# A change to a kernel

A Trainium2 kernel in Tile for eight cores. Each change is traced through the code before it is run; then its result is given, and at the end why.

## The inputs

From the reference program:

~~~python
D_MODEL = 1024
BATCH = 1
SEQ = 256
DEPTH = 2
N_A_LAYERS = DEPTH // 2
N_B_LAYERS = DEPTH - N_A_LAYERS
CONV_WIDTH = 3
FFN_HIDDEN = -(-8 * D_MODEL // (3 * 256)) * 256
N_HEADS = 16
N_KV_GROUPS = 4
HEADS_PER_GROUP = N_HEADS // N_KV_GROUPS
HEAD_DIM = 64
L_CMP = 32
D_CMP = 16
L_SLC = 64
N_SEL = 16
WINDOW = 512
CMP_HIDDEN = 256
Q_BLOCK = 64
N_KV_SETS = 6
RMS_EPS = 1e-5
NEG_INF = -1e30
FORCE_BONUS = 1e4
kernel_name = "yoco_shortconv_nsa_hybrid"
_drawn_inputs = setup_float32
def setup_float32(seed: int = 0) -> dict:
    key = jax.random.key(0)
    ks = jax.random.split(key, 24)
    def w(k, shape, fan_in):
        return jax.random.normal(k, shape, jnp.float32) * (fan_in ** -0.5)
    def gain(k, shape):
        return 1.0 + 0.02 * jax.random.normal(k, shape, jnp.float32)
    D, F = D_MODEL, FFN_HIDDEN
    kv_w = N_KV_GROUPS * HEAD_DIM
    qg_w = N_HEADS * HEAD_DIM + 3 * N_HEADS
    return {
        "x": jax.random.normal(ks[0], (BATCH, SEQ, D), jnp.float32),
        "a_norm": gain(ks[1], (N_A_LAYERS, D)),
        "a_w_in": w(ks[2], (N_A_LAYERS, D, 3 * D), D),
        "a_conv": w(ks[3], (N_A_LAYERS, CONV_WIDTH, D), CONV_WIDTH),
        "a_w_out": w(ks[4], (N_A_LAYERS, D, D), D),
        "kv_norm": gain(ks[5], (D,)),
        "w_kv": w(ks[6], (D, N_KV_SETS * kv_w), D),
        "cmp_pe_k": 0.02 * jax.random.normal(ks[7], (L_CMP, HEAD_DIM), jnp.float32),
        "cmp_w1_k": w(ks[8], (L_CMP * HEAD_DIM, CMP_HIDDEN), L_CMP * HEAD_DIM),
        "cmp_w2_k": w(ks[9], (CMP_HIDDEN, HEAD_DIM), CMP_HIDDEN),
        "cmp_pe_v": 0.02 * jax.random.normal(ks[10], (L_CMP, HEAD_DIM), jnp.float32),
        "cmp_w1_v": w(ks[11], (L_CMP * HEAD_DIM, CMP_HIDDEN), L_CMP * HEAD_DIM),
        "cmp_w2_v": w(ks[12], (CMP_HIDDEN, HEAD_DIM), CMP_HIDDEN),
        "b_norm": gain(ks[13], (N_B_LAYERS, D)),
        "b_w_qg": w(ks[14], (N_B_LAYERS, D, qg_w), D),
        "b_w_o": w(ks[15], (N_B_LAYERS, N_HEADS * HEAD_DIM, D), N_HEADS * HEAD_DIM),
        "f_norm": gain(ks[16], (DEPTH, D)),
        "f_w_gu": w(ks[17], (DEPTH, D, 2 * F), D),
        "f_w_down": w(ks[18], (DEPTH, F, D), F),
        "final_norm": gain(ks[19], (D,)),
    }
def setup_float32(seed=0):
    import zlib
    import numpy as np
    out = dict(_drawn_inputs(seed))
    spreads = {}
    factors = {'kv_norm': 8.0,
     'cmp_pe_k': 26.177,
     'cmp_pe_v': 64.0,
     'b_norm': 8.0,
     'f_norm': 3.616,
     'final_norm': 8.043}
    for name, (base, spread) in spreads.items():
        noise = np.random.default_rng([zlib.crc32(name.encode()), seed]).standard_normal(out[name].shape)
        drawn = base * np.exp(spread * noise) if base else spread * noise
        out[name] = __import__('jax').numpy.asarray(drawn.astype(out[name].dtype))
    for name, factor in factors.items():
        out[name] = (out[name] * factor).astype(out[name].dtype)
    return out
def setup_inputs():
    return {k: jnp.asarray(v).astype(jnp.bfloat16) for k, v in setup_float32(0).items()}
~~~

## The kernel

This version passes the check below. Parts that the changes do not touch are left out, as marked.

~~~python
import numpy as np
import ml_dtypes
from concourse import mybir
import concourse.bass as bass
F32 = mybir.dt.float32
F16 = mybir.dt.float16
BF = mybir.dt.bfloat16
I32 = mybir.dt.int32
AF = mybir.ActivationFunctionType
ALU = mybir.AluOpType
AX = mybir.AxisListType
ALL8 = ("core_a", "core_b", "hbm")
T = 128
FH = 352
# ... lines 15 to 26 left out
def _consts(nc):
# ... lines 28 to 36 left out
    cbf = np.concatenate([mask, mask.T, cm, cmt], 1).astype(ml_dtypes.bfloat16)
    q = (np.arange(64)[:, None] % 16 == np.arange(64)[None, :] % 16).astype(np.float32)
    rv = (np.arange(128) >= 31).astype(np.float32)[:, None]
    c32 = np.concatenate([np.concatenate([q, np.zeros((64, 64))], 0), rv], 1).astype(np.float32)
# ... lines 41 to 54 left out
def kernel(tc, ins, outs):
    nc = tc.nc
    V, S, G, PE, SY = nc.vector, nc.scalar, nc.gpsimd, nc.tensor, nc.sync
    out = outs[0]
    pid = nc.sync.partition_id()
    deye, d16, did, dbf, d32, dqa, dka = _consts(nc)
    H = range(2)
    with tc.sbuf_pool(name="w", bufs=1) as wp, tc.sbuf_pool(name="wk", bufs=2) as wk, \
            tc.psum_pool(name="mm", bufs=6) as pm, tc.psum_pool(name="tp", bufs=2) as pt, \
            tc.manual_schedule():
        def mm(name="mm"):
            return pm.tile([128, 512], F32, name=name, tag="mm")
        def tp(name="tp"):
            return pt.tile([128, 1024], F16, name=name, tag="tp")
        def sb(name, shape, dt=F16):
            return wp.tile(shape, dt, name=name)
        def tmp(name, shape, dt=F32):
            return wk.tile(shape, dt, name=name, tag=name)
        def bt(ap, shape):
            return ap.unsqueeze(len(ap.shape)).to_broadcast(shape)
        flight = []
        def dep(i, on):
            tc.add_manual_dep(i.ins, on.ins.name, mybir.DependencyInfo(
                mybir.DependencyClass.Sync, mybir.DependencyReason.DATA), reason="load window")
        def load(out_, in_, gated=True, after=None):
            i = SY.dma_start(out=out_, in_=in_)
            if after is not None:
                dep(i, after)
            if gated:
                if len(flight) >= 4:
                    tc.add_manual_dep(i.ins, flight[-4].ins.name, mybir.DependencyInfo(
                        mybir.DependencyClass.Sync, mybir.DependencyReason.DATA), reason="bounded queue")
                flight.append(i)
            return i
        xt = [sb(f"xt{h}", [128, 1024], BF) for h in H]
        eyeb = sb("eyeb", [128, 128], BF)
        ga8 = sb("ga8", [8, 128], BF)
        gst = sb("gst", [7, 128], BF)
        identbf = eyeb[:]
        SY.dma_start(out=xt[0][:], in_=ins["x"][0, 0:T, :])
        S.dma_start(out=eyeb[:], in_=deye[:, :])
        S.dma_start(out=ga8[:], in_=ins["a_norm"][0].rearrange("(j p) -> j p", p=128))
        S.dma_start(out=xt[1][:], in_=ins["x"][0, T:2 * T, :])
        dumb = sb("dumb", [128, 512], BF)
# ... lines 99 to 101 left out
        onesb = sb("onesb", [128, 1], BF)
        V.memset(onesb[:], 1.0)
        kvr = sb("kvr", [128, 2, 16, 18])
        G.memset(kvr[:], 0.0)
        vt = [sb(f"vt{h}", [128, 2, 65]) for h in H]
        vc = sb("vc", [15, 65])
        for t in vt:
            G.memset(t[:, :, 64:65], 1.0)
        G.memset(vc[:, 64:65], 1.0)
        def warm(n, cols=512):
            for _ in range(n):
                d = mm("warm")
                PE.matmul(d[:, 0:cols], dumb[:, 0:128], dumb[:, 0:cols], start=True, stop=True)
        wview = ins["a_w_in"][0].rearrange("(k p) (t c) -> p k t c", p=128, t=3)
        win = [sb(f"win{t}", [128, 8, 128], BF) for t in range(3)]
        def load_win(t):
            for k in (0, 4):
                load(win[t][:, k:k + 4, :], wview[:, k:k + 4, t, bass.ds(pid * 128, 128)])
        load_win(1)
        load(gst[0:3, :], ins["a_conv"][0], False)
# ... lines 122 to 127 stand in the diff
        id16 = sb("id16", [128, 128])
        ident16 = id16[:]
        xown = sb("xown", [128, 2, 128], BF)
        load(xown[:], ins["x"][0].rearrange("(h p) c -> p h c", p=128)[:, :, bass.ds(pid * 128, 128)])
        wout = sb("wout", [128, 8, 128], BF)
# ... lines 133 to 153 stand in the diff
        kT = sb("kT", [66, 2, 256])
# ... lines 155 to 173 stand in the diff
        def load_rest(after):
            load_w1(1, after)
            for i, n in enumerate("kv"):
                load(w2[i][:], ins[f"cmp_w2_{n}"].rearrange("(k p) c -> p k c", p=128), False)
            load(wo[:], ins["b_w_o"][0].rearrange("(p j) c -> p j c", j=8))
            load_gu(1)
            load_dn(1)
            load(pmat[:, bass.ds(pid * 128, 128)], did[:, :], False)
            load(c16[:], d16[:, :])
# ... lines 183 to 202 stand in the diff
            return dg
        bu_all = [sb(f"bu_all{h}", [128, 8, T]) for h in H]
        o_all = [sb(f"o_all{h}", [128, 8, T]) for h in H]
        hg_all = [[sb(f"hg_all{i}{h}", [128, 8, T]) for h in H] for i in range(3)]
        ss_all = [[sb(f"ss_all{i}{h}", [128, 8, 1], F32) for h in H] for i in range(3)]
        p_all = [sb(f"p_all{h}", [128, 8, T]) for h in H]
        f_all = [sb(f"f_all{h}", [128, 1024]) for h in H]
        y_all = [sb(f"y_all{h}", [64, 8, 256], BF) for h in H]
        wka = sb("wka", [128, 8, 256])
        wkb = sb("wkb", [128, 8, 262])
        shared = [t[:] for t in (*bu_all, *o_all, *hg_all[0], *hg_all[1], *hg_all[2], *ss_all[0], *ss_all[1], *ss_all[2], *p_all, *f_all, *y_all, wka, wkb)]
        with tc.collective(replica_groups=[list(range(8))], shared_outs=shared, sems=len(shared)) as cc:
            sems = iter(cc.sems)
            def send(dst, src, **kw):
                s = next(sems)
                inc = cc.remote_dma_broadcast_einops(dst, src, remote_sem=s, **kw)
                cc.wait_inc(s, inc, acquire=[dst])
            AG = "R p f -> S p R f"
# ... lines 221 to 227 stand in the diff
            gA = sb("gA", [128, 8], F32)
            V.tensor_copy(out=gA[:], in_=gap[:, 0:8])
            xps = []
            for h in H:
                ps = tp("xps").bitcast(BF)
                for k in range(8):
                    PE.transpose(ps[:, k * 128:(k + 1) * 128], xt[h][:, k * 128:(k + 1) * 128], identbf)
                xps.append(ps)
# ... lines 236 to 253 stand in the diff
            cv = sb("cv", [128, 2 + 256])
            V.memset(cv[:, 0:2], 0.0)
# ... lines 256 to 268 stand in the diff
                PE.matmul(pr[:, h * T:(h + 1) * T], ones32[:], dg0[h][:], start=True, stop=True)
            r2b = sb("r2b", [128, 256], F32)
# ... lines 271 to 279 stand in the diff
                PE.matmul(pu_[:, 0:256], cvd[:, j, :], cv[:, j:j + 256], start=j == 0, stop=j == 2)
            bb = sb("bb", [128, 256], F32)
            V.tensor_mul(out=bb[:], in0=pcv[0][:, 0:256], in1=rb0[:])
            for h in H:
                bu = sb(f"bu{h}", [128, T])
                V.tensor_mul(out=bu[:], in0=pu_[:, h * T:(h + 1) * T], in1=bb[:, h * T:(h + 1) * T])
                send(bu_all[h][:], bu[:], **AGX)
            warm(3)
            hgs = [[sb(f"hg{i}{h}", [128, T]) for h in H] for i in range(3)]
# ... lines 289 to 321 stand in the diff
                V.tensor_copy(out=kvr[:, i, 0:16:2, 16], in_=ps[:, 0:8])
                V.tensor_copy(out=kvr[:, i, 0:16:2, 17], in_=ps[:, 8:16])
            KS = ((0, 128), (1, 128), (2, 96))
            def ffn(l, i, down, first=None, mid=None, last=None):
                pg, pu, act, actT = [], [], [None] * 2, [None] * 2
# ... lines 327 to 350 stand in the diff
                    for k, n in KS:
# ... lines 352 to 400 stand in the diff
                for r in range(8):
# ... lines 402 to 410 stand in the diff
                x = hg_all[1][h]
                first = None
                if 0 in js:
                    pj[h], pv[h] = mm("pj"), mm("pv")
                for j in js:
                    o, w = ((256, wka[:, :, 0:128]), (128, wka[:, :, 128:256]), (0, wkb[:, :, 0:128]), (None, None))[j]
                    for k in range(8):
                        if j < 3:
                            m_ = PE.matmul(pj[h][:, o:o + T], w[:, k, :], x[:, k, :], start=k == 0, stop=k == 7)
                        else:
                            m_ = PE.matmul(pv[h][:, 0:134], x[:, k, :], wkb[:, k, 128:262], start=k == 0, stop=k == 7)
                        first = first or m_
                return first
            r, rt, rb1 = [None] * 2, [None] * 2, [None] * 2
            dg1 = [None] * 2
            def rstd_row(h):
                pr = mm("pr")
                PE.matmul(pr[:, 0:T], ones32[:], dg1[h][:], start=True, stop=True)
# ... lines 429 to 435 stand in the diff
            def evac_kvr(h):
                n0 = 8 * h
                raw = pj[h][:, 256:384].rearrange("p (n m) -> p m n", m=16)
                rm = rb1[h][:].rearrange("p (n m) -> p m n", m=16)
                for i in range(2):
                    p = slice(64 * i, 64 * i + 64)
                    V.tensor_mul(out=kvr[0:64, i, :, n0:n0 + 8], in0=raw[p], in1=rm[p])
                S.copy(out=kvr[64:128, :, 0:15, n0:n0 + 8], in_=kvr[0:64, :, 1:16, n0:n0 + 8])
                S.copy(out=kvr[64:128, :, 15, 7 * h:7 * h + 7 + h], in_=kvr[0:64, :, 0, n0 + 1 - h:n0 + 8])
            def evac_qk(h):
                t0 = h * T
                for b in range(2):
                    V.tensor_mul(out=kT[0:64, b, t0:t0 + T], in0=pj[h][64 * b:64 * b + 64, 128:256], in1=rb1[h][64 * b:64 * b + 64, :])
                for hd in range(2):
                    V.scalar_tensor_tensor(out=qT[h][0:64, hd, :], in0=pj[h][64 * hd:64 * hd + 64, 0:128], scalar=0.125,
                                           in1=rb1[h][64 * hd:64 * hd + 64, :], op0=ALU.mult, op1=ALU.mult)
            def evac_v(h):
                gate[h] = sb(f"gate{h}", [128, 6], F32)
                S.activation(out=gate[h][:], in_=pv[h][:, 128:134], func=AF.Tanh, scale=r[h][:, 0:1])
                S.activation(out=vt[h][:, :, 0:64], in_=pv[h][:, 0:128].rearrange("p (a b) -> p a b", a=2), func=AF.Copy, scale=rt[h][:, 0:1])
            def fix_gate(h):
                V.tensor_scalar(out=gate[h][:], in0=gate[h][:], scalar1=0.5, scalar2=0.5, op0=ALU.mult, op1=ALU.add)
                if h == 0:
                    V.tensor_scalar_mul(out=gate[h][:, 0:6:3], in0=gate[h][:, 0:6:3], scalar1=c32[:, 64:65])
            def bc(ap, n):
                return ap.unsqueeze(1).to_broadcast([ap.shape[0], n, ap.shape[1]])
            nm, st, ET, po, so, pso = [None] * 2, [None] * 2, [None] * 2, [None] * 2, [None] * 2, [None] * 2
            sc = [None] * 2
            def scores(h):
                if h == 0:
                    s = mm("s")
                    for hd in range(2):
                        PE.matmul(s[:, 256 * hd:256 * hd + 256], qT[0][:, hd, :], kT[:, :, 0:T], start=hd == 0, stop=False)
                    PE.matmul(s[:].rearrange("p (u k) -> p u k", u=4), identbf, bc(mask, 4), start=False, stop=True)
                    sc[h] = [s]
                else:
                    sc[h] = []
                    for hd in range(2):
                        s = mm("s")
                        PE.matmul(s[:], qT[1][:, hd, :], kT[:, :, :], start=True, stop=False)
                        PE.matmul(s[:].rearrange("p (b k) -> p b k", b=2)[:, :, T:2 * T], identbf, bc(mask, 2), start=False, stop=True)
                        sc[h].append(s)
            def maxima(h, hd=0):
                if hd == 0:
                    nm[h] = sb(f"nm{h}", [128, 4], BF)
                n = 4 >> h
                V.tensor_reduce(out=nm[h][:, 2 * hd:2 * hd + n], in_=sc[h][hd][:].rearrange("p (u k) -> p u k", u=n), axis=AX.X, op=ALU.max, negate=True)
            def scoresT(h):
                st[h] = []
                for kt in range(h + 1):
                    s = mm("st")
                    for b in range(2):
                        PE.matmul(s[:, 256 * b:256 * b + 256], kT[:, b, kt * T:(kt + 1) * T], qT[h][:], start=b == 0, stop=False)
                    if kt == h:
                        PE.matmul(s[:].rearrange("p (u k) -> p u k", u=4), identbf, bc(maskT, 4), start=False, stop=False)
                    st[h].append(s)
            def softmax(h):
                ET[h] = sb(f"ET{h}", [128, h + 1, 512])
                for kt in range(h + 1):
                    for b in range(2):
                        for hd in range(2):
                            o = 256 * b + 128 * hd
                            PE.matmul(st[h][kt][:, o:o + T], nm[h][:, 2 * hd + b:2 * hd + b + 1].to_broadcast([128, T]), identbf, start=False, stop=b == 1 and hd == 1)
                    S.activation(out=ET[h][:, kt, :], in_=st[h][kt][:], func=AF.Exp)
            def pv_main(h):
                po[h] = mm("po")
                for hd in range(2):
                    for b in range(2):
                        o = 65 * (3 * hd + 1 + b)
                        for kt in range(h + 1):
                            PE.matmul(po[h][:, o:o + 65], ET[h][:, kt, 256 * b + 128 * hd:256 * b + 128 * hd + T], vt[kt][:, b, :],
                                      start=kt == 0, stop=kt == h)
            def weigh(h, lo, hi):
                w = tmp(f"w{lo}", [128, 2, 3])
                pov = po[h][:, 0:390].rearrange("p (a b c) -> p a b c", a=2, b=3)
                gv = gate[h][:].rearrange("p (a b) -> p a b", a=2)
                V.reciprocal(out=w[:, :, lo:hi], in_=pov[:, :, lo:hi, 64])
                if lo == 0:
                    for hd in range(2):
                        V.tensor_scalar(out=so[h][:, 0, hd, :], in0=pov[:, hd, 0, 0:64], scalar1=w[:, hd, 0:1], scalar2=gv[:, hd, 0:1], op0=ALU.mult, op1=ALU.mult)
                else:
                    V.tensor_mul(out=w[:, :, lo:hi], in0=w[:, :, lo:hi], in1=gv[:, :, lo:hi])
                    V.tensor_mul(out=so[h][:, lo:hi, :, :].rearrange("p b a d -> p a b d"), in0=pov[:, :, lo:hi, 0:64], in1=bt(w[:, :, lo:hi], [128, 2, hi - lo, 64]))
# ... lines 519 to 584 stand in the diff
                          bc(cbf[0:15, 286 + T * h:286 + T * h + T], 2), start=False, stop=False)
            for h in H:
                for hd in range(2):
                    u = 2 * h + hd
                    PE.matmul(sct[0:15, u * T:(u + 1) * T], nmc[:, u:u + 1].to_broadcast([128, 15]), identbf, start=False, stop=u == 3)
# ... lines 590 to 618 stand in the diff
                S.activation(out=sqt[:], in_=ones32[:, 0:1], func=AF.Sqrt)
            epst = sb("epst", [64, 1], F32)
# ... lines 621 to 626 stand in the diff
                sqf = tmp("sqf", [64, 256])
                ssf = tmp("ssf", [64, 1])
                S.activation(out=sqf[:], in_=pf[0:64, 0:256], func=AF.Square, accum_out=ssf[:, 0:1])
                yg = tmp("yg", [64, 256])
                V.tensor_mul(out=yg[:], in0=pf[0:64, 0:256], in1=gfin[:])
                pq = mm("pq")
                PE.matmul(pq[0:64, 0:1], c32[0:64, 0:64], ssf[:], start=True, stop=True)
                rf = tmp("rf", [64, 1])
                S.activation(out=rf[:], in_=pq[0:64, 0:1], func=AF.Sqrt, scale=1.0 / 1024, bias=epst[:, 0:1])
                V.reciprocal(out=rf[:], in_=rf[:])
                yo = sb(f"yo{h}", [64, 256], BF)
                V.tensor_scalar_mul(out=yo[:], in0=yg[:], scalar1=rf[:, 0:1])
                send(y_all[h][:], yo[:], repeat=AG)
            for h in H:
                for j in range(4):
                    eng = SY if j % 2 == 0 else S
                    eng.dma_start(out=out[0, h * T:(h + 1) * T, 256 * j:256 * j + 256].rearrange("(r q) c -> q r c", r=8),
                                  in_=y_all[h][16 * j:16 * j + 16, :, :])
~~~

## The check

Each version is built for the chip and then run in the instruction-level simulator with its race detector on. The run must end, and the outputs must be finite and agree with the reference within bounds. A version can fail by a data race, a semaphore race, a deadlock, NaN or inf, wrong values, a read of memory that it has not written, or a refusal by the build. The simulator fills memory that was never written with NaN and refuses most reads of bytes that still belong to an earlier tile. Tile gives a tile its slot at its first write; tiles of one tag take their slots in the order in which the code first writes them, while other ready work may be reordered; a deadlock over slots is found when the kernel is built.

## Change 1, to the kernel above

~~~diff
--- before.py
+++ after.py
@@ -122,6 +122,9 @@
         load(gst[3:5, :], ins["f_norm"][:, :], False)
         load(gst[5:6, :], ins["kv_norm"][:].unsqueeze(0), False)
         load(gst[6:7, :], ins["b_norm"][:, :], False)
+        pe = [sb(f"pe{i}", [16, 128], BF) for i in range(2)]
+        for i, n in enumerate("kv"):
+            load(pe[i][:], ins[f"cmp_pe_{n}"].rearrange("(a b) d -> a (b d)", b=2), False)
         load_win(2)
         load_win(0)
         c16 = sb("c16", [128, 112])
@@ -133,21 +136,18 @@
         load(wout[:], ins["a_w_out"][0].rearrange("(p j) c -> p j c", j=8))
         wgu = [sb(f"wgu{l}", [128, 8, 2, FH], BF) for l in range(2)]
         wdn = [sb(f"wdn{l}", [128, 3, 1024], BF) for l in range(2)]
-        def load_gu(l):
+        def load_gu(l, which=(0, 1, 2, 3), after=None):
             gv = ins["f_w_gu"][l].rearrange("(k p) (t c) -> p k t c", p=128, t=2)
-            for k0 in (0, 4):
-                for t in range(2):
-                    load(wgu[l][:, k0:k0 + 4, t, :], gv[:, k0:k0 + 4, t, bass.ds(pid * FH, FH)])
+            for w in which:
+                t, k0 = w // 2, 4 * (w % 2)
+                load(wgu[l][:, k0:k0 + 4, t, :], gv[:, k0:k0 + 4, t, bass.ds(pid * FH, FH)], after=after)
         def load_dn(l):
             for k in range(2):
                 load(wdn[l][:, k, :], ins["f_w_down"][l, 128 * k:128 * k + 128, :])
             load(wdn[l][0:96, 2, :], ins["f_w_down"][l, 256:352, :])
-        load_gu(0)
+        load_gu(0, (0,))
         wkvr = sb("wkvr", [128, 6, 4, 64], BF)
-        load(wkvr[:], ins["w_kv"].rearrange("p (t g d) -> p t g d", t=6, g=4))
         wqgr = sb("wqgr", [128, 1072], BF)
-        load(wqgr[:], ins["b_w_qg"][0])
-        load_dn(0)
         cbf = sb("cbf", [128, 542], BF)
         c32 = sb("c32", [128, 65], F32)
         qT = [sb(f"qT{h}", [66, 2, 128]) for h in H]
@@ -155,19 +155,21 @@
         kcT = sb("kcT", [66, 15])
         w1 = [sb(f"w1{i}", [128, 16, 256], BF) for i in range(2)]
         w2 = [sb(f"w2{i}", [128, 2, 64], BF) for i in range(2)]
-        pe = [sb(f"pe{i}", [16, 128], BF) for i in range(2)]
         wo = sb("wo", [128, 8, 128], BF)
         pmat = sb("pmat", [128, 1024])
         gfin = sb("gfin", [64, 256], BF)
         G.memset(pmat[:], 0.0)
-        for h in H:
-            load(qT[h][64:66, :, :].rearrange("p a b -> p (a b)"), dqa[:, bass.ds(pid, 1), :].rearrange("a o b -> a (o b)"), False)
-        load(kT[64:66, :, :].rearrange("p a b -> p (a b)"), dka[:, 0:512], False)
-        load(kcT[64:66, :], dka[:, 512:527], False)
-        for i, n in enumerate("kv"):
-            load(pe[i][:], ins[f"cmp_pe_{n}"].rearrange("(a b) d -> a (b d)", b=2), False)
-        load(cbf[:], dbf[:, :])
-        load(c32[:], d32[:, :], False)
+        def load_mid(after):
+            load_gu(0, (2, 3), after)
+            load(wkvr[:], ins["w_kv"].rearrange("p (t g d) -> p t g d", t=6, g=4))
+            load(wqgr[:], ins["b_w_qg"][0])
+            load_dn(0)
+            for h in H:
+                load(qT[h][64:66, :, :].rearrange("p a b -> p (a b)"), dqa[:, bass.ds(pid, 1), :].rearrange("a o b -> a (o b)"), False)
+            load(kT[64:66, :, :].rearrange("p a b -> p (a b)"), dka[:, 0:512], False)
+            load(kcT[64:66, :], dka[:, 512:527], False)
+            load(cbf[:], dbf[:, :])
+            load(c32[:], d32[:, :], False)
         def load_w1(i, after):
             for q in range(4):
                 load(w1[i][:, 4 * q:4 * q + 4, :], ins[f"cmp_w1_{'kv'[i]}"][512 * q:512 * q + 512, :].rearrange("(k p) c -> p k c", p=128), after=after)
@@ -183,20 +185,22 @@
             for j in range(4):
                 load(gfin[16 * j:16 * j + 16, :], ins["final_norm"][256 * j:256 * j + 256].unsqueeze(0).to_broadcast([16, 256]), False)
         mask, maskT = cbf[:, 0:128], cbf[:, 128:256]
-        def rsqrt16(vs, name):
-            rs = [sb(f"{name}r{i}", [128, 1], F32) for i in range(len(vs))]
-            a = [tmp(f"ra{i}", [128, 1]) for i in range(len(vs))]
-            y = [tmp(f"ry{i}", [128, 1]) for i in range(len(vs))]
-            for i, v in enumerate(vs):
-                V.tensor_scalar(out=a[i][:].bitcast(I32), in0=v.bitcast(I32), scalar1=1, scalar2=None, op0=ALU.arith_shift_right)
-            for i, v in enumerate(vs):
-                V.tensor_scalar(out=y[i][:].bitcast(I32), in0=a[i][:].bitcast(I32), scalar1=-1.0, scalar2=float(0x5f3759df), op0=ALU.mult, op1=ALU.add)
-            for c, o in ((-3.0, y), (-12.0, rs)):
-                for i, v in enumerate(vs):
-                    V.scalar_tensor_tensor(out=a[i][:], in0=y[i][:], scalar=v, in1=y[i][:], op0=ALU.mult, op1=ALU.mult)
-                for i, v in enumerate(vs):
-                    V.scalar_tensor_tensor(out=o[i][:], in0=a[i][:], scalar=c, in1=y[i][:], op0=ALU.add, op1=ALU.mult)
-            return rs
+        def rsqrt16(v, name):
+            o = sb(f"{name}r", [128, 1], F32)
+            a = sb(f"{name}a", [128, 1], F32)
+            y = sb(f"{name}y", [128, 1], F32)
+            steps = [lambda: V.tensor_scalar(out=a[:].bitcast(I32), in0=v.bitcast(I32), scalar1=1, scalar2=None, op0=ALU.arith_shift_right),
+                     lambda: V.tensor_scalar(out=y[:].bitcast(I32), in0=a[:].bitcast(I32), scalar1=-1.0, scalar2=float(0x5f3759df),
+                                             op0=ALU.mult, op1=ALU.add)]
+            for c, d in ((-3.0, y), (-12.0, o)):
+                steps.append(lambda: V.scalar_tensor_tensor(out=a[:], in0=y[:], scalar=v, in1=y[:], op0=ALU.mult, op1=ALU.mult))
+                steps.append(lambda c=c, d=d: V.scalar_tensor_tensor(out=d[:], in0=a[:], scalar=c, in1=y[:], op0=ALU.add, op1=ALU.mult))
+            return o, steps
+        def run(*lists):
+            for i in range(max(len(l) for l in lists)):
+                for l in lists:
+                    if i < len(l):
+                        l[i]()
         def spread(r, name):
             dg = tmp("dg", [128, 128])
             V.tensor_scalar(out=dg[:], in0=ident16, scalar1=r[:, 0:1], scalar2=2.0, op0=ALU.mult, op1=ALU.mult)
@@ -221,7 +225,7 @@
             AGX = dict(repeat="R (q j) t -> S (R q) j t", sizes={"j": 8})
             A2A = "R p S t -> S p R t"
             warm(6)
-            xT = sb("xT", [128, 8, 256])
+            xT = sb("xT", [128, 2, 8, T])
             ss0 = sb("ss0", [128, 2], F32)
             gap = mm("gap").bitcast(BF)
             PE.transpose(gap[:, 0:8], ga8[:], eyeb[0:8, 0:8])
@@ -236,18 +240,22 @@
             for h in H:
                 scr = tmp("scr", [128, 1024], BF)
                 S.activation(out=scr[:], in_=xt[h][:], func=AF.Square, accum_out=ss0[:, h:h + 1])
-            for h, a, n in ((0, 0, 4), (1, 0, 4), (0, 4, 4)):
-                V.tensor_mul(out=xT[:, a:a + n, h * T:(h + 1) * T], in0=xps[h][:, a * 128:(a + n) * 128].rearrange("p (k t) -> p k t", k=n),
+            gps = mm("gps").bitcast(BF)
+            PE.transpose(gps[:, 0:7], gst[0:7, :], eyeb[0:7, 0:7])
+            for h, a, n in ((0, 0, 4), (0, 4, 4), (1, 0, 4)):
+                V.tensor_mul(out=xT[:, h, a:a + n, :], in0=xps[h][:, a * 128:(a + n) * 128].rearrange("p (k t) -> p k t", k=n),
                              in1=bt(gA[:, a:a + n], [128, n, T]))
             for k in range(4, 8):
-                S.activation(out=xT[:, k, T:2 * T], in_=xps[1][:, k * 128:(k + 1) * 128], func=AF.Copy, scale=gA[:, k:k + 1])
+                S.activation(out=xT[:, 1, k, :], in_=xps[1][:, k * 128:(k + 1) * 128], func=AF.Copy, scale=gA[:, k:k + 1])
             warm(3)
             S.copy(out=ident16, in_=identbf)
             v0 = sb("v0", [128, 2], F32)
             V.tensor_scalar_add(out=v0[:], in0=ss0[:], scalar1=1024 * 1e-5)
-            r0 = rsqrt16([v0[:, 0:1], v0[:, 1:2]], "r0")
-            dg0 = [spread(r0[h], "") for h in H]
+            r0 = [rsqrt16(v0[:, h:h + 1], f"r0{h}") for h in H]
+            run(r0[0][1], r0[1][1])
+            dg0 = [spread(r0[h][0], "") for h in H]
             gT = sb("gT", [128, 7], F32)
+            V.tensor_copy(out=gT[:], in_=gps[:, 0:7])
             FG = [gT[:, 3:4], gT[:, 4:5]]
             GK, GB = gT[:, 5:6], gT[:, 6:7]
             cvd = sb("cvd", [128, 3, 128], BF)
@@ -256,13 +264,8 @@
             pcv = [mm(f"pcv{t}") for t in range(3)]
             def inproj(t):
                 for k in range(8):
-                    PE.matmul(pcv[t][:, 0:256], win[t][:, k, :], xT[:, k, :], start=k == 0, stop=k == 7)
+                    PE.matmul(pcv[t][:, 0:256], win[t][:, k, :], xT[:, :, k, :], start=k == 0, stop=k == 7)
             inproj(1)
-            gps = mm("gps").bitcast(BF)
-            PE.transpose(gps[:, 0:7], gst[0:7, :], eyeb[0:7, 0:7])
-            V.tensor_copy(out=gT[:], in_=gps[:, 0:7])
-            for j in range(3):
-                S.activation(out=cvd[:, j, :], in_=identbf, func=AF.Copy, scale=gT[:, j:j + 1])
             inproj(2)
             pr = mm("pr")
             for h in H:
@@ -271,9 +274,12 @@
             S.activation(out=r2b[:], in_=pr[:, 0:256], func=AF.Square)
             rb0 = sb("rb0", [128, 256], F32)
             S.copy(out=rb0[:], in_=pr[:, 0:256])
+            for j in range(3):
+                S.activation(out=cvd[:, j, :], in_=identbf, func=AF.Copy, scale=gT[:, j:j + 1])
             csb = sb("csb", [128, 256], F32)
             V.tensor_mul(out=csb[:], in0=pcv[1][:, 0:256], in1=r2b[:])
-            V.tensor_mul(out=cv[:, 2:258], in0=pcv[2][:, 0:256], in1=csb[:])
+            cv_ = V.tensor_mul(out=cv[:, 2:258], in0=pcv[2][:, 0:256], in1=csb[:])
+            load_gu(0, (1,), cv_)
             inproj(0)
             pu_ = mm("pconv")
             for j in range(3):
@@ -289,33 +295,39 @@
             hr = [[sb(f"hr{i}{h}", [128, T]) for h in H] for i in range(3)]
             hr[1] = hgs[1]
             ssb = [[sb(f"ssb{i}{h}", [128, 1], F32) for h in H] for i in range(3)]
-            def part_ss(i, h, src):
+            def square(src):
                 sq = tmp("sq", [128, T], BF)
                 S.activation(out=sq[:], in_=src, func=AF.Square)
+                return sq
+            def part_ss(i, h, sq):
                 pss = mm("pss")
                 PE.matmul(pss[:, 0:1], sq[:], onesb[:], start=True, stop=True)
-                V.tensor_scalar_add(out=ssb[i][h][:], in0=pss[:, 0:1], scalar1=128 * 1e-5)
+                return lambda: V.tensor_scalar_add(out=ssb[i][h][:], in0=pss[:, 0:1], scalar1=128 * 1e-5)
             def send_ss(i, h):
                 send(ss_all[i][h][:], ssb[i][h][:], repeat=AG)
             def rstd16(i, h):
-                ss = tmp("ssr", [128, 1])
-                V.reduce_sum(out=ss[:], in_=ss_all[i][h][:].rearrange("p r o -> p o r"), axis=AX.X)
-                return rsqrt16([ss[:, 0:1]], f"rs{i}{h}")[0]
-            def out_proj(i, wt, all_, res, gain, nw):
+                ss = sb(f"ss{i}{h}", [128, 1], F32)
+                r_, steps = rsqrt16(ss[:, 0:1], f"rs{i}{h}")
+                return r_, [lambda: V.reduce_sum(out=ss[:], in_=ss_all[i][h][:].rearrange("p r o -> p o r"), axis=AX.X)] + steps
+            def out_proj(i, wt, all_, res, gain, nw, then=None):
+                sq = []
                 for h in H:
                     ps = mm("pwo")
                     PE.matmul(ps[:, 0:T], *res(h), start=True, stop=False)
                     for j in range(8):
                         PE.matmul(ps[:, 0:T], wt[:, j, :], all_[h][:, j, :], start=False, stop=j == 7)
-                    S.activation(out=hgs[i][h][:], in_=ps[:, 0:T], func=AF.Copy, scale=gain)
+                    e_ = S.activation(out=hgs[i][h][:], in_=ps[:, 0:T], func=AF.Copy, scale=gain)
+                    if h == 0 and then:
+                        then(e_)
                     send(hg_all[i][h][:], hgs[i][h][:], repeat=AG)
+                    sq.append(square(ps[:, 0:T]))
                     V.tensor_copy(out=hr[i][h][:], in_=ps[:, 0:T])
                 warm(nw)
                 for h in H:
-                    part_ss(i, h, hr[i][h][:])
+                    part_ss(i, h, sq[h])()
                 for h in H:
                     send_ss(i, h)
-            out_proj(0, wout, bu_all, lambda h: (xown[:, h, :], identbf), FG[0], 4)
+            out_proj(0, wout, bu_all, lambda h: (xown[:, h, :], identbf), FG[0], 3, load_mid)
             for i in range(2):
                 ps = tp("peps").bitcast(BF)
                 PE.transpose(ps[:, 0:16], pe[i][:], eyeb[0:16, 0:16])
@@ -327,24 +339,21 @@
                 for h in H:
                     pg.append(mm("pg"))
                     pu.append(mm("pu"))
-                def gu(h, ks):
+                def gu(h, t, ks):
                     for k in ks:
-                        m_ = PE.matmul(pg[h][:, 0:FH], hg_all[i][h][:, k, :], wgu[l][:, k, 0, :], start=k == 0, stop=k == 7)
-                        PE.matmul(pu[h][:, 0:FH], hg_all[i][h][:, k, :], wgu[l][:, k, 1, :], start=k == 0, stop=k == 7)
-                        if k == 0 and h == 0 and first:
+                        m_ = PE.matmul((pg, pu)[t][h][:, 0:FH], hg_all[i][h][:, k, :], wgu[l][:, k, t, :], start=k == 0, stop=k == 7)
+                        if k == 0 and h == 0 and t == 0 and first:
                             first(m_)
-                r, rr = [], []
-                for h in H:
-                    r.append(rstd16(i, h))
-                    rr.append(tmp(f"rr{h}", [128, 1]))
-                    V.scalar_tensor_tensor(out=rr[h][:], in0=r[h][:], scalar=2.0, in1=r[h][:], op0=ALU.mult, op1=ALU.mult)
-                def swiglu(h):
-                    th = tmp("th", [128, FH])
-                    S.activation(out=th[:], in_=pg[h][:, 0:FH], func=AF.Tanh, scale=r[h][:, 0:1])
-                    a = tmp("a", [128, FH])
-                    V.scalar_tensor_tensor(out=a[:], in0=th[:], scalar=1.0, in1=pg[h][:, 0:FH], op0=ALU.add, op1=ALU.mult)
+                th, a = [None] * 2, [None] * 2
+                def tanh(h):
+                    th[h] = tmp("th", [128, FH])
+                    S.activation(out=th[h][:], in_=pg[h][:, 0:FH], func=AF.Tanh, scale=r[h][:, 0:1])
+                def mul1(h):
+                    a[h] = tmp("a", [128, FH])
+                    V.scalar_tensor_tensor(out=a[h][:], in0=th[h][:], scalar=1.0, in1=pg[h][:, 0:FH], op0=ALU.add, op1=ALU.mult)
+                def mul2(h):
                     act[h] = tmp("act", [128, FH], F16)
-                    V.scalar_tensor_tensor(out=act[h][:], in0=pu[h][:, 0:FH], scalar=rr[h][:, 0:1], in1=a[:], op0=ALU.mult, op1=ALU.mult)
+                    V.scalar_tensor_tensor(out=act[h][:], in0=pu[h][:, 0:FH], scalar=rr[h][:, 0:1], in1=a[h][:], op0=ALU.mult, op1=ALU.mult)
                 def turn(h):
                     ps = tp("aps")
                     actT[h] = tmp("actT", [128, 3, T], F16)
@@ -352,49 +361,64 @@
                         PE.transpose(ps[0:n, k * 128:(k + 1) * 128], act[h][:, 128 * k:128 * k + n], ident16)
                     V.tensor_copy(out=actT[h][:, 0:2, :].rearrange("p a b -> p (a b)"), in_=ps[:, 0:256])
                     S.copy(out=actT[h][0:96, 2, :], in_=ps[0:96, 256:384])
-                gu(0, range(8))
+                gu(0, 0, range(8))
+                rA, rB = rstd16(i, 0), rstd16(i, 1)
+                run(rA[1], rB[1])
+                r = [rA[0], rB[0]]
+                rr = [tmp(f"rr{h}", [128, 1]) for h in H]
+                for h in H:
+                    V.scalar_tensor_tensor(out=rr[h][:], in0=r[h][:], scalar=2.0, in1=r[h][:], op0=ALU.mult, op1=ALU.mult)
+                tanh(0)
+                gu(0, 1, range(8))
+                mul1(0)
+                mul2(0)
+                gu(1, 0, range(8))
+                tanh(1)
+                mul1(1)
                 if mid:
                     mid()
-                swiglu(0)
-                gu(1, range(7))
+                gu(1, 1, range(4))
                 turn(0)
-                gu(1, range(7, 8))
-                swiglu(1)
-                down(0, actT[0])
+                gu(1, 1, range(4, 8))
+                mul2(1)
+                down(0, actT, lambda: turn(1))
                 if last:
                     last()
-                turn(1)
-                down(1, actT[1])
+                down(1, actT)
             def evac2(dst, ps, hf):
                 if hf == 0:
                     S.copy(out=dst, in_=ps)
                 else:
-                    V.tensor_copy(out=dst, in_=ps)
-            def down0(h, actT):
+                    V.tensor_copy(out=dst[:, 0:256], in_=ps[:, 0:256])
+                    S.copy(out=dst[:, 256:512], in_=ps[:, 256:512])
+            def down0(h, actT, between=None):
                 part = tmp("part", [128, 8, T], F16)
                 for hf in range(2):
                     pd = mm("pd")
                     for m in range(4):
                         for k, n in KS:
                             PE.matmul(pd[:, m * T:(m + 1) * T], wdn[0][0:n, k, (4 * hf + m) * 128:(4 * hf + m + 1) * 128],
-                                      actT[0:n, k, :], start=k == 0, stop=k == 2)
+                                      actT[h][0:n, k, :], start=k == 0, stop=k == 2)
                     evac2(part[:, 4 * hf:4 * hf + 4, :].rearrange("p a b -> p (a b)"), pd[:], hf)
+                    if hf == 0 and between:
+                        between()
                 send(p_all[h][:], part[:], rearrange=A2A)
             def send_w():
                 wsa = sb("wsa", [128, 8, 256])
                 wsb = sb("wsb", [128, 8, 262])
-                for e in range(2):
+                for e, E in ((0, V), (1, G)):
                     va = wsa[:, e::2, :].rearrange("p g (t d) -> p t g d", t=4)
-                    V.tensor_scalar_mul(out=va[:, 0:3], in0=wkvr[:, 0:3], scalar1=GK)
-                    V.tensor_scalar_mul(out=va[:, 3], in0=wkvr[:, 4], scalar1=GK)
+                    E.tensor_scalar_mul(out=va[:, 0:3], in0=wkvr[:, 0:3], scalar1=GK)
+                    E.tensor_scalar_mul(out=va[:, 3], in0=wkvr[:, 4], scalar1=GK)
                     vb = wsb[:, e::2, 128:256].rearrange("p g (t d) -> p t g d", t=2)
-                    V.tensor_scalar_mul(out=vb, in0=wkvr[:, 3:6:2], scalar1=GK)
+                    E.tensor_scalar_mul(out=vb, in0=wkvr[:, 3:6:2], scalar1=GK)
                 S.activation(out=wsb[:, :, 0:128], in_=wqgr[:, 0:1024].rearrange("p (s c) -> p s c", s=8), func=AF.Copy, scale=GB)
                 S.activation(out=wsb[:, :, 256:262], in_=wqgr[:, 1024:1072].rearrange("p (s c) -> p s c", s=8), func=AF.Copy, scale=GB)
                 send(wka[:], wsa[:], rearrange=A2A)
                 send(wkb[:], wsb[:], rearrange=A2A)
             ffn(0, 0, down0, lambda m: load_w1(0, m), send_w)
-            warm(3)
+            add_ss = [None] * 2
+            bias = sb("bias", [128, 4], F32)
             for h in H:
                 ps = mm("psum")
                 PE.matmul(ps[:, 0:T], ident16, hr[0][h][:], start=True, stop=False)
@@ -402,9 +426,19 @@
                     PE.matmul(ps[:, 0:T], ident16, p_all[h][:, r, :], start=False, stop=r == 7)
                 V.tensor_copy(out=hgs[1][h][:], in_=ps[:, 0:T])
                 send(hg_all[1][h][:], hgs[1][h][:], repeat=AG)
-                part_ss(1, h, hgs[1][h][:])
-                send_ss(1, h)
-            warm(2)
+                sq = square(hgs[1][h][:])
+                if h == 0:
+                    pb = mm("pb")
+                    for c in range(2):
+                        for l in range(16):
+                            m, a0 = (2 * l, 16) if l < 8 else (2 * l - 16, 17)
+                            PE.matmul(pb[:, c:c + 1], w1[0][:, l, c * 128:(c + 1) * 128], kvr[:, 0, m, a0:a0 + 1], start=l == 0, stop=l == 15)
+                add_ss[h] = part_ss(1, h, sq)
+                if h == 0:
+                    add_ss[0]()
+                    send_ss(1, 0)
+            V.tensor_copy(out=bias[:, 0:2], in_=pb[:, 0:2])
+            warm(1)
             pj, pv = [None] * 2, [None] * 2
             gate = [None] * 2
             def proj(h, js):
@@ -429,7 +463,6 @@
                 rb1[h] = sb(f"rb1{h}", [128, T], F32)
                 S.copy(out=rb1[h][:], in_=pr[:, 0:T])
             def rstd_col(h):
-                r[h] = rstd16(1, h)
                 dg1[h] = spread(r[h], "")
                 rt[h] = tmp(f"rt{h}", [128, 1])
                 V.tensor_scalar_mul(out=rt[h][:], in0=r[h][:], scalar1=2.0)
@@ -519,66 +552,67 @@
             def collect(h, bs):
                 for b in bs:
                     PE.matmul(pso[h][:, 0:T], so[h][:, b, :, :].rearrange("p a d -> p (a d)"), ident16, start=b == 1, stop=b == 0)
+            def hidden(i, n):
+                ph = mm("ph")
+                for c in range(2):
+                    for l in range(16):
+                        m, a0 = (2 * l, 0) if l < 8 else (2 * l - 16, 1)
+                        PE.matmul(ph[:, 32 * c:32 * c + n], w1[i][:, l, c * 128:(c + 1) * 128], kvr[:, i, m, a0:a0 + n], start=l == 0, stop=l == 15)
+                return ph[:, 0:64].rearrange("p (a b) -> p a b", a=2)
+            hb = [sb(f"hb{i}", [128, 2, 15], F32) for i in range(2)]
+            th = [sb(f"tht{i}", [128, 2, 15], F32) for i in range(2)]
+            hidT = [sb(f"hidT{i}", [128, 2, 15]) for i in range(2)]
+            def add_bias(i, phv):
+                V.tensor_add(out=hb[i][:], in0=phv[:, :, 0:15], in1=bt(bias[:, 2 * i:2 * i + 2], [128, 2, 15]))
+                S.activation(out=th[i][:], in_=hb[i][:], func=AF.Tanh, scale=0.5)
+            def silu2(i):
+                V.scalar_tensor_tensor(out=hidT[i][:], in0=th[i][:], scalar=1.0, in1=hb[i][:], op0=ALU.add, op1=ALU.mult)
             m_ = proj(0, range(4))
             load_rest(m_)
+            rA, rB = rstd16(1, 0), rstd16(1, 1)
+            r = [rA[0], rB[0]]
+            run(rA[1][:4])
+            add_ss[1]()
+            send_ss(1, 1)
+            run(rA[1][4:])
             rstd_col(0)
+            run(rB[1])
             rstd_col(1)
+            rstd_row(0)
             proj(1, range(2))
-            rstd_row(0)
+            rstd_row(1)
             proj(1, range(2, 4))
-            rstd_row(1)
-            evac_v(0)
             evac_qk(0)
             evac_kvr(0)
+            evac_kvr(1)
             scores(0)
             scoresT(0)
-            evac_v(1)
-            evac_kvr(1)
             maxima(0)
             evac_qk(1)
+            evac_v(0)
+            evac_v(1)
+            phk = hidden(0, 15)
+            add_bias(0, phk)
+            phv = hidden(1, 17)
             softmax(0)
-            ph = mm("ph")
-            for i in range(2):
-                for c in range(2):
-                    o_ = (2 * i + c) * 32
-                    for l in range(16):
-                        m, a0 = (2 * l, 0) if l < 8 else (2 * l - 16, 1)
-                        PE.matmul(ph[:, o_:o_ + 17], w1[i][:, l, c * 128:(c + 1) * 128], kvr[:, i, m, a0:a0 + 17], start=l == 0, stop=l == 15)
-            phv = ph[:, 0:128].rearrange("p (a b) -> p a b", a=4)
-            hidT = sb("hidT", [128, 4, 15])
-            bias = sb("bias", [128, 4], F32)
-            hb = tmp("hb", [128, 4, 15])
-            th = tmp("tht", [128, 4, 15])
-            scores(1)
-            scoresT(1)
-            pv_main(0)
-            maxima(1, 0)
-            V.tensor_copy(out=bias[:], in_=phv[:, :, 16])
-            V.tensor_add(out=hb[:], in0=phv[:, :, 0:15], in1=bt(bias[:], [128, 4, 15]))
-            S.activation(out=th[:], in_=hb[:], func=AF.Tanh, scale=0.5)
-            maxima(1, 1)
-            V.scalar_tensor_tensor(out=hidT[:], in0=th[:], scalar=1.0, in1=hb[:], op0=ALU.add, op1=ALU.mult)
+            silu2(0)
             pk = tp("pk").bitcast(F32)
             for c in range(2):
-                PE.matmul(pk[0:64, 0:15], w2[0][:, c, :], hidT[:, c, :], start=c == 0, stop=c == 1)
-            for c in range(2):
-                PE.matmul(pk[0:15, 64:128], hidT[:, 2 + c, :], w2[1][:, c, :], start=c == 0, stop=c == 1)
+                PE.matmul(pk[0:64, 0:15], w2[0][:, c, :], hidT[0][:, c, :], start=c == 0, stop=c == 1)
+            V.tensor_copy(out=bias[:, 2:4], in_=phv[:, :, 16])
+            add_bias(1, phv)
             V.tensor_scalar_mul(out=kcT[0:64, :], in0=pk[0:64, 0:15], scalar1=0.5)
-            softmax(1)
-            S.activation(out=vc[:, 0:64], in_=pk[0:15, 64:128], func=AF.Copy, scale=0.5)
+            scores(1)
             nmc = sb("nmc", [128, 4], BF)
             psc, sct = mm("psc"), mm("sct")
             for h in H:
                 for hd in range(2):
                     PE.matmul(psc[:, 15 * (2 * h + hd):15 * (2 * h + hd) + 15], qT[h][:, hd, :], kcT[:], start=h == 0 and hd == 0, stop=False)
                 PE.matmul(psc[:, 30 * h:30 * h + 30].rearrange("p (a b) -> p a b", a=2), identbf, bc(cbf[:, 256 + 15 * h:271 + 15 * h], 2), start=False, stop=h == 1)
-            for h in H:
-                fix_gate(h)
+            silu2(1)
             V.tensor_reduce(out=nmc[:], in_=psc[:, 0:60].rearrange("p (u k) -> p u k", u=4), axis=AX.X, op=ALU.max, negate=True)
-            for h in H:
-                so[h] = sb(f"so{h}", [128, 3, 2, 64])
-                pso[h] = tp("pso").bitcast(F32)
-            weigh(0, 1, 3)
+            maxima(1, 0)
+            maxima(1, 1)
             for h in H:
                 PE.matmul(sct[0:15, 256 * h:256 * h + 256], kcT[:], qT[h][:], start=h == 0, stop=False)
                 PE.matmul(sct[0:15, 256 * h:256 * h + 256].rearrange("p (a b) -> p a b", a=2), eyeb[0:15, 0:15],
@@ -590,29 +624,47 @@
             ETc = sb("ETc", [15, 512])
             for h in H:
                 S.activation(out=ETc[:, 256 * h:256 * h + 256], in_=sct[0:15, 256 * h:256 * h + 256], func=AF.Exp)
-            pv_main(1)
-            collect(0, (1, 2))
-            weigh(1, 1, 3)
-            for h in H:
+            pvc = tp("pvc").bitcast(F32)
+            for c in range(2):
+                PE.matmul(pvc[0:15, 0:64], hidT[1][:, c, :], w2[1][:, c, :], start=c == 0, stop=c == 1)
+            S.activation(out=vc[:, 0:64], in_=pvc[0:15, 0:64], func=AF.Copy, scale=0.5)
+            pv_main(0)
+            for h in H:
+                so[h] = sb(f"so{h}", [128, 3, 2, 64])
+            def pv_cmp(h):
                 for hd in range(2):
                     PE.matmul(po[h][:, 65 * 3 * hd:65 * 3 * hd + 65], ETc[:, (2 * h + hd) * T:(2 * h + hd + 1) * T], vc[:], start=True, stop=True)
-            collect(1, (1, 2))
-            for h in H:
-                weigh(h, 0, 1)
-                collect(h, (0,))
+            def finish(h):
+                collect(h, (1, 2, 0))
                 ob = sb(f"ob{h}", [128, T])
                 S.copy(out=ob[:], in_=pso[h][:, 0:T])
                 send(o_all[h][:], ob[:], **AGX)
-            warm(4)
-            out_proj(2, wo, o_all, lambda h: (ident16, hgs[1][h][:]), FG[1], 4)
-            def down1(h, actT):
+            fix_gate(0)
+            fix_gate(1)
+            weigh(0, 1, 3)
+            scoresT(1)
+            softmax(1)
+            pv_cmp(0)
+            weigh(0, 0, 1)
+            pv_main(1)
+            pv_cmp(1)
+            weigh(1, 1, 3)
+            weigh(1, 0, 1)
+            for h in H:
+                pso[h] = tp("pso").bitcast(F32)
+                finish(h)
+            warm(2)
+            out_proj(2, wo, o_all, lambda h: (ident16, hgs[1][h][:]), FG[1], 3)
+            def down1(h, actT, between=None):
                 part = sb(f"partf{h}", [128, 1024])
                 for hf in range(2):
                     pd = mm("pdf")
                     PE.matmul(pd[:], hr[2][h][:], pmat[:, hf * 512:(hf + 1) * 512], start=True, stop=False)
                     for k, n in KS:
-                        PE.matmul(pd[:], actT[0:n, k, :], wdn[1][0:n, k, hf * 512:(hf + 1) * 512], start=False, stop=k == 2)
+                        PE.matmul(pd[:], actT[h][0:n, k, :], wdn[1][0:n, k, hf * 512:(hf + 1) * 512], start=False, stop=k == 2)
                     evac2(part[:, 512 * hf:512 * hf + 512], pd[:], hf)
+                    if hf == 0 and between:
+                        between()
                 send(f_all[h][:], part[:], rearrange="R (S q) c -> S (R q) c", sizes={"q": 16})
             def pre_sqrt():
                 sqt = tmp("sqt", [128, 1])
@@ -621,6 +673,8 @@
             V.memset(epst[:], 1e-5)
             ffn(1, 2, down1, last=pre_sqrt)
             for h in H:
+                if h == 1:
+                    warm(4)
                 pf = mm("pf")
                 for j in range(4):
                     PE.matmul(pf[0:64, 0:256], c16[:, 48 - 16 * j:112 - 16 * j], f_all[h][:, 256 * j:256 * j + 256], start=j == 0, stop=j == 3)
~~~

### Trace

1. Inventory by hunk.
 - `pe` tiles and loads move earlier.
 - `load_gu` takes `which`/`after`; most layer-0 loads move into `load_mid`.
 - `rsqrt16` returns a tile and a step list; `run` interleaves lists.
 - `xT` becomes `[128, 2, 8, T]`; `gps` (tag mm) and `gT` move up; `cvd` moves down.
 - `load_gu(0, (1,), cv_)` is added.
 - `square`/`part_ss` are split; `out_proj` gains `then`.
 - `ffn` is reordered; `evac2` splits one bank over V and S; `send_w` puts half its products on G.
 - A new PSUM tile `pb` gives the K bias; the second half's statistic is delayed.
 - Attention is reordered with `hidden`, `add_bias`, `silu2`, `pvc`, `pv_cmp`, `finish`.
 - `down1` gets the `between` hook, and `warm(4)` is added at the end.

2. Do the split loads cover every byte? `t, k0 = w // 2, 4 * (w % 2)`: w=0 gives t0 k0-3, w=1 t0 k4-7, w=2 t1 k0-3, w=3 t1 k4-7. Layer 0 is loaded by (0,), (1,), (2,3), layer 1 by the default of all four. The first read, `gu(0, 0, range(8))`, follows all of them in the code. `wkvr` and `wqgr` are first read in `send_w`, `wdn[0]` in `down0`, and `cbf`, `kT[64:66]`, `qT[64:66]` in `scores`. `c32` is first read in `fix_gate`. All come after `then(e_)` in `out_proj(0, ...)`. `pe` is still loaded before its transposes.

3. Can the SY queue block itself? `load_gu(0, (1,), cv_)` waits for the product of `pcv[2]` and `csb`, which needs `win[1]`, `win[2]`, all queued earlier. `load_mid(e_)` waits for the first output projection, which needs `wout`, queued earlier, and `bu_all`, sent earlier in the code. `load_w1(0, m)` waits for a `gu` matmul on t=0, k=0, already loaded. No wait points forward.

4. `rsqrt16` closures: do late-bound names break? `c` and `d` are bound by defaults; `a`, `y`, `v` never change within a call. Steps: shift, magic, then (mul, add) twice, six in all; `rstd16` puts `reduce_sum` first, seven. `run(rA[1][:4])` then `run(rA[1][4:])` covers 0-3 and 4-6. The scratch tiles are named per call (`rs00a`, `rs01a`), so interleaving shares nothing. `r = [rA[0], rB[0]]` rebinds the outer name before `rstd_col` and `evac_v` read it. `ffn` has its own `r`, bound before `tanh(0)`.

5. `xT`: h=0 gets k 0-3 and 4-7 from V, h=1 gets 0-3 from V and 4-7 from S. `inproj` streams `xT[:, :, k, :]`, 2 x 128 = 256 columns, into 256 outputs, in token order. `gps` reads gst rows 0-6, all loaded; `gT` is written before `cvd` and `FG` readers.

6. Early mm slots (six): `gps` lives over `warm(3)`. The first writes then go pcv1, pcv2, pr, pcv0, pconv. The copy to `gT` needs only `gps` and stands before these, so five live tiles fit. xps uses the two tp slots, and both are drained before `peps`.

7. `out_proj`: S reads `ps` for the evacuation and the square, V for `hr`. That is one bank and two engines, which the Trainium skill's PSUM page calls a collision when simultaneous. Tile orders any same-bank pair of two engines within a tensor. The same rule covers `evac2`, where V takes 0:256 and S 256:512 of `pd`: serialized, so the split is safe. The two `sq` tiles fit two buffers.

8. `ffn`: first writes are pg0, pu0, pg1, pu1, then `pd`. `mul1(0)` and `mul2(0)` free pg0 and pu0, `mul1(1)` frees pg1, `mul2(1)` frees pu1 before `down`. At most four are live before `pd`. V waits for pu0 only after `gu(0, 1, ...)` is in PE's stream. `turn(1)` runs inside `down(0, ...)` after half 0, setting `actT[1]` before `down(1, actT)`. Tags `act`, `actT`, `th`, `a`, `part` each have two live tiles at most per call.

9. `send_w` on G: operands are `wkvr` (SBUF), `GK = gT[:, 5:6]` (SBUF) and `wsa`/`wsb` (SBUF). No PSUM is touched, so the rule that GpSimd cannot reach PSUM is kept. The shapes are [128,3,4,64] on both sides, and e::2 selects four disjoint groups for V and G. S writes wsb columns 0:128 and 256:262, V and G 128:256. Every element is written before the sends.

10. `pb`: the old bias was column 16 of a 17-wide window, i.e. kvr index 16 for a0=0 and 17 for a0=1. The new pairs are (2l,16) and (2l-16,17), identical. Those kvr columns hold `pe` data written before `ffn(0, ...)`; `w1[0]` is loaded at that `ffn`. Group c=1 starts after c=0 has finished, so its bit clearing loses nothing. `hidden(0, 15)` leaves out column 16 and nobody reads it; `hidden(1, 17)` reaches kvr index 17, inside 18.

11. The delayed statistic: does holding `pss` for h=1 block slots? After the loop the live tiles are pb (read next by V), pss1, pj0, pv0. V runs `rA[1][:4]`, which needs only ss_all[1][0], sent by every core in the loop, then `add_ss[1]()` and `send_ss(1, 1)`. `rB` waits for ss_all[1][1] after that send. No cross-core cycle. The sends still number 24, matching `len(shared)` of 24.

12. Middle mm slots: pr0, pj1, pr1, pv1 on top of pj0, pv0 make six. `evac_qk(0)` and `evac_kvr(0)` release pj0 before s and st0, and the pr tiles are copied out. Live then: pv0, pj1, pv1, s, st0. `maxima(0)`, `evac_qk(1)`, `evac_v` leave st0 before the two `ph` tiles. Later: two score tiles, psc, sct; then po0, two st, po1. None passes six. tp: pk, pvc, pso0, pso1, each reader standing before the reuse.

13. `pv_cmp(0)` writes po0 columns 0-64 and 195-259 with `start=True`, after `pv_main(0)` wrote 65-194 and 260-389. Does the start destroy these? The Trainium skill's PSUM page says that it clears bits, not data, and their groups are finished; `weigh(0, 1, 3)` also stands before `pv_cmp(0)`. V's reads and PE's writes of the bank are serialized. `ETc` and `vc` are written before; gates are fixed before the first `weigh`. `collect(h, (1, 2, 0))` starts at b=1 and stops at b=0.

14. `softmax(1)` uses `nm[1]` from `maxima(1, 0)` and `(1, 1)`, both earlier. `add_bias(1, phv)` follows `bias[:, 2:4]`. `silu2(1)` precedes `pvc`. SBUF use changes by at most a few hundred bytes, in small tiles.

15. Weighing: no fault was found. The riskiest new access is V and S reading halves of one `pd` bank in `evac2`, closed by Tile's same-bank ordering. Next is the held `pss` for h=1, closed by `add_ss[1]()` standing before `rstd_row(0)`. The forecast is a pass.

Verdict before the run: it passes the check (chance of passing: 86 in 100).

### Result

The version passed the check.

## Why change 1 passed

A near version read memory that it had not written, or went out of bounds:

~~~text
concourse.bass_interp.WorkerFailure: Worker process crashed during simulation: 1 (exit code 1), 3 (exit code 1), 4 (exit code 1), 5 (exit code 1), 6 (exit code 1), 7 (exit code 1), 8 (exit code 1)
Worker 1 raised RuntimeError: Attempt to read data for sbuf tensor ssb11_365 (id: 106) accessed memory that's uninitialized
(The other workers' errors are in this exception's `raised`, and on stderr.)
~~~

From that version to this one:

~~~diff
--- before.py
+++ after.py
@@ -437,5 +437,5 @@
                 if h == 0:
                     add_ss[0]()
-                send_ss(1, h)
+                    send_ss(1, 0)
             V.tensor_copy(out=bias[:, 0:2], in_=pb[:, 0:2])
             warm(1)
@@ -574,4 +574,5 @@
             run(rA[1][:4])
             add_ss[1]()
+            send_ss(1, 1)
             run(rA[1][4:])
             rstd_col(0)
~~~

`part_ss` no longer writes the statistic. It issues the square's matmul and returns a lambda, and only that lambda's `V.tensor_scalar_add(out=ssb[i][h][:], ...)` fills `ssb[i][h]`. For the second half the call is postponed to `add_ss[1]()`, after the loop, after `proj(0, range(4))` and after `run(rA[1][:4])`.

The send must therefore move too. In this version `send_ss(1, 0)` stands directly under `add_ss[0]()` inside `if h == 0:`, and `send_ss(1, 1)` follows `add_ss[1]()`.

The near version kept `send_ss(1, h)` in the loop for both halves. At h=1 it read `ssb[1][1]` before any instruction had written it. The message names `ssb11_365` as uninitialized, which matches the name `ssb{i}{h}` with i=1, h=1. The rule comes from the message and the code: dependencies follow the order in which the code writes the instructions, so a send traced before its writer cannot wait for it.

The delay also closes no cycle. `run(rA[1][:4])` needs only `ss_all[1][0]`, which was sent in the loop. `run(rB[1])`, the reader of `ss_all[1][1]`, stands after `send_ss(1, 1)`.

On a chip. No chip run of this version is shown, and a pass in the simulator leaves that open.

The trace in hindsight. The forecast was right. Step 11 decided it: it placed `send_ss(1, 1)` after `add_ss[1]()` and before `run(rB[1])`. It asked about slots, cycles and the number of sends, though, and never whether the bytes of `ssb[1][1]` are written before the send reads them. Step 15 ranked `evac2` as riskier.

Step 9 is false in "The shapes are [128,3,4,64] on both sides": that holds only for `va[:, 0:3]`; `va[:, 3]` is [128,4,64] and `vb` is [128,2,4,64], each matching its input.

The recounts of 24 sends against 24 shared buffers and of six and seven steps hold. The pass settles, at the build, the doubts over PSUM slots and, in the simulator, those over the shared `pd` bank and `pv_cmp`.

To carry over. When a helper is changed to return a deferred write instead of issuing it, check that every send or read of that buffer stands after the call of the returned function, in each loop trip, including trips where the call is postponed.
